# A change to a kernel

A Trainium2 kernel in raw Bass. Each change is traced through the code before it is run; then its result is given, and at the end why.

## The inputs

From the reference program:

~~~python
D_MODEL = 1024
BATCH = 1
SEQ = 1024
DEPTH = 1
N_ATT_HEADS = 4
QK_DIM = 64
V_DIM = 2 * QK_DIM
ATT_QK_WIDTH = N_ATT_HEADS * 2 * QK_DIM
ATT_WIDTH = N_ATT_HEADS * V_DIM
POOL_WINDOWS = (2, 4, 8, 16)
N_POOL_GROUPS = len(POOL_WINDOWS)
POOL_WIDTH = D_MODEL - ATT_WIDTH
POOL_GROUP_DIM = POOL_WIDTH // N_POOL_GROUPS
MIX_WIDTH = ATT_WIDTH + POOL_WIDTH
IN_WIDTH = 2 * ATT_QK_WIDTH + ATT_WIDTH + POOL_WIDTH
N_BUCKETS = 32
MAX_DISTANCE = 128
Q_BLOCK = 128
N_EXPERTS = 32
TOP_K = 4
D_FF = D_MODEL
SWIGLU_LIMIT = 7.0
SWIGLU_ALPHA = 1.702
EXPERT_BLOCK = 128
EPS = 1e-5
kernel_name = "hybrid_diffattn_pool_moe_encoder"
_drawn_inputs = setup_inputs
def setup_inputs(seed: int = 0) -> dict:
    key = jax.random.key(seed)
    ks = jax.random.split(key, 24)
    nrm = lambda k, shape, s: jax.random.normal(k, shape, jnp.float32) * s
    L, D, E, F = DEPTH, D_MODEL, N_EXPERTS, D_FF
    return {
        "x": nrm(ks[0], (BATCH, SEQ, D), 1.0),
        "rel_table": nrm(ks[1], (N_BUCKETS, N_ATT_HEADS), 0.5),
        "norm1": 1.0 + nrm(ks[2], (L, D), 0.05),
        "w_in": nrm(ks[3], (L, D, IN_WIDTH), D ** -0.5),
        "lambda_q1": nrm(ks[4], (L, QK_DIM), 0.1),
        "lambda_k1": nrm(ks[5], (L, QK_DIM), 0.1),
        "lambda_q2": nrm(ks[6], (L, QK_DIM), 0.1),
        "lambda_k2": nrm(ks[7], (L, QK_DIM), 0.1),
        "subln_g": 1.0 + nrm(ks[8], (L, V_DIM), 0.05),
        "w_pool": nrm(ks[9], (L, N_POOL_GROUPS, POOL_GROUP_DIM, POOL_GROUP_DIM), POOL_GROUP_DIM ** -0.5),
        "pool_scale": 1.0 + nrm(ks[10], (L, POOL_WIDTH), 0.1),
        "w_out": nrm(ks[11], (L, MIX_WIDTH, D), MIX_WIDTH ** -0.5),
        "norm2": 1.0 + nrm(ks[12], (L, D), 0.05),
        "w_router": nrm(ks[13], (L, D, E), D ** -0.5),
        "b_router": nrm(ks[14], (L, E), 0.01),
        "w_gate": nrm(ks[15], (L, E, D, F), D ** -0.5),
        "b_gate": nrm(ks[16], (L, E, F), 0.01),
        "w_up": nrm(ks[17], (L, E, D, F), D ** -0.5),
        "b_up": nrm(ks[18], (L, E, F), 0.01),
        "w_down": nrm(ks[19], (L, E, F, D), F ** -0.5),
        "b_down": nrm(ks[20], (L, E, D), 0.01),
        "final_norm": 1.0 + nrm(ks[21], (D,), 0.05),
    }
def setup_inputs(seed=0):
    import zlib
    import numpy as np
    out = dict(_drawn_inputs(seed))
    spreads = {}
    factors = {'b_router': 2.685, 'b_gate': 8.0, 'b_up': 22.55, 'b_down': 8.0}
    for name, (base, spread) in spreads.items():
        noise = np.random.default_rng([zlib.crc32(name.encode()), seed]).standard_normal(out[name].shape)
        drawn = base * np.exp(spread * noise) if base else spread * noise
        out[name] = __import__('jax').numpy.asarray(drawn.astype(out[name].dtype))
    for name, factor in factors.items():
        out[name] = (out[name] * factor).astype(out[name].dtype)
    return out
~~~

## The kernel

This version passes the check below. Parts that the changes do not touch are left out, as marked.

~~~python
import math
from contextlib import ExitStack
import concourse.bass as bass
from concourse import mybir
F32 = mybir.dt.float32
BF16 = mybir.dt.bfloat16
I32 = mybir.dt.int32
U32 = mybir.dt.uint32
ALU = mybir.AluOpType
ACT = mybir.ActivationFunctionType
AX_X = mybir.AxisListType.X
P = 128
SEQ = 1024
D = 1024
TT = SEQ // P
DT = D // P
HALF = 512
HEADS = 4
QK = 64
# ... lines 20 to 23 left out
BIAS_W = 1920
EXPERTS = 32
TOP_K = 4
CHUNK = 128
MAX_ITEMS = SEQ * TOP_K // CHUNK + EXPERTS
BLK = 256
UNIT = 4
KINDS = 3
TABLE = MAX_ITEMS + 3
ROW_SET = 8
ROW_SETS = EXPERTS // ROW_SET
# ... lines 35 to 41 left out
def encoder_kernel(nc, t, out):
    with ExitStack() as ctx:
        def sb(name, cols, dt=F32):
            return ctx.enter_context(nc.sbuf_tensor(name, [P, cols], dt))
        def sem(name):
            return ctx.enter_context(nc.semaphore(name))
# ... lines 48 to 50 left out
        X = sb("x", 8192)
        Z = sb("work", 19552)
        PS = ctx.enter_context(nc.psum_tensor("psum", [P, 8 * HALF], F32))
# ... lines 54 to 59 stand in the diff
        neglam = sb("neglam", 1)
        halfneg = sb("halfneg", UNIT)
# ... lines 62 to 97 left out
        prob = Z[:, 12352:12352 + SETS * 2048].rearrange("p (s m n) -> p s m n", s=SETS, m=2)
        aT = Z[:, 18528:19552].rearrange("p (k n) -> p k n", k=TT)
# ... lines 100 to 106 stand in the diff
        pick = Z[:, 6400:7424].rearrange("p (i k e) -> p i k e", i=TT, k=TOP_K)
        after = Z[:, 8448:8512].bitcast(BF16)
        ones = Z[:, 8512:8576].bitcast(BF16)
        onesf = Z[:, 8576:8704]
        diag = Z[:, 8704:8704 + 4 * TABLE]
# ... lines 112 to 117 left out
        parts_e = parts.rearrange("p (e i c) -> p e i c", e=EXPERTS, i=TT)
        parts_i = parts.rearrange("p (e i c) -> p i e c", e=EXPERTS, i=TT)
        taken = [9000]
        def small(cols):
            taken[0] += cols
            assert taken[0] <= 12288
            return Z[:, taken[0] - cols:taken[0]]
# ... lines 125 to 128 left out
        mask = small(128).bitcast(BF16).rearrange("p (i e) -> p i e", i=TT)
        over = small(7 * EXPERTS).rearrange("p (e c) -> p e c", e=EXPERTS)
        gate = small(32).rearrange("p (i k) -> p i k", i=TT)
        b_r, cnt, nit, endi, shift, onese, is_exp, ejunk, iota_e = (small(EXPERTS) for _ in range(9))
        gsum, ginv, iota_p, iota_t, missing, limits = (small(c) for c in (8, 8, 1, 1, 1, 7))
# ... lines 134 to 155 stand in the diff
        last_of, first = bounds[:, 0:TABLE], bounds[:, 2 * TABLE:]
        total = small(2)[0:1, :].bitcast(I32)
# ... lines 158 to 186 left out
        brep_d = nc.dram_tensor("bias_rows_repeated", [HEADS, P, 2048], F32)
# ... lines 188 to 244 left out
        s_lgt = sem("router_logits_ready")
        s_small2 = sem("router_in")
# ... lines 247 to 253 stand in the diff
        s_mask = sem("mask_ready")
        s_rank = sem("rank_psum")
        s_gex = sem("gate_shift_ready")
        s_ge = sem("gate_exp_ready")
# ... lines 258 to 267 stand in the diff
        s_accin = sem("residual_stored")
        s_found = sem("places_ready")
        s_dest = sem("dest_ready")
        s_gates = sem("gates_ready")
        s_parts = sem("parts_ready")
# ... lines 273 to 276 left out
        s_xtp = sem("rows_psum")
        s_xT = sem("xT_ready")
# ... lines 279 to 308 left out
        s_ldve = sem("last_item_step")
# ... lines 310 to 321 left out
        def proj_out(n):
            half, c = divmod(n, 16)
            cols = slice(half * HALF, (half + 1) * HALF)
# ... lines 325 to 335 left out
        def _(sp):
# ... lines 337 to 344 left out
            for dst, src in ((reltab, t["rel_table"]), (onehot, t["onehot"]),
                             (edge[:, :], t["edges"].partition_broadcast(P))):
                sp.dma_start(dst, src).then_inc(s_small, 16)
# ... lines 348 to 355 left out
            for h in range(HEADS):
                sp.wait_ge(s_proj, N_PROJ // 2 + 4 if h < 2 else N_PROJ)
                src = bass.AP(brep_d, h * P * 2048 + P - 1, [[2047, P], [1, BIAS_W]])
# ... lines 359 to 366 stand in the diff
            for n, name in enumerate(("b_gate", "b_up", "b_down")):
# ... lines 368 to 370 left out
            def load_gu(m, half, e):
                ks = slice(4 * half, 4 * half + 4)
                src = wgu_d[m][:, e, ks, :]
                if len(src.shape) == 4:
                    src = src.rearrange("p e k n -> p (e k) n")
                sp.dma_start(wgu[:, m, ks, :], src).then_inc(s_wk[half], 16)
            def load_dn(half, e):
                ks = slice(4 * half, 4 * half + 4)
                src = wdn_d[:, e, ks, :]
                if len(src.shape) == 4:
                    src = src.rearrange("p e k n -> p (e k) n")
                sp.dma_start(wdn[:, ks, :], src).then_inc(s_wk[2 + half], 16)
            def bias_rows(b):
                for part in range(3):
                    to = slice(32 * b + part, 32 * b + part + 3 * ROW_SET - 2, 3)
                    dst = brow_sets[to, :].rearrange("p (s n) -> p s n", s=ROW_SETS)
                    for m in range(2):
                        sp.dma_start(dst[:, :, m * BLK:(m + 1) * BLK], bsrc[part, b, :, :, m, :]).then_inc(s_browin, 16)
                    sp.dma_start(dst[:, :, HALF:], dsrc[part, b % 2]).then_inc(s_browin, 16)
# ... lines 390 to 414 left out
            n_items = sp.value_load(total[0:1, 0:1], min_val=EXPERTS, max_val=MAX_ITEMS)
# ... lines 416 to 431 left out
            kind = sp.value_load(items[0:1, bass.ds(n_items + (2 * TABLE - 1), 1)], min_val=0, max_val=KINDS - 1)
# ... lines 433 to 442 left out
        def _(pl):
            step = [0]
            def link(ins):
                step[0] += 1
                ins.then_inc(s_pl, 1)
                pl.wait_ge(s_pl, step[0])
# ... lines 449 to 464 left out
            for g in range(GROUPS):
                src = pT[:, g, :]
                lo, hi = 1, SEQ + 2 * PAD
                for r in range(g + 1):
                    dst = win[:, r % 2, :]
# ... lines 470 to 474 left out
                    src = dst
# ... lines 476 to 516 left out
            def gate_parts(i):
# ... lines 518 to 526 left out
                pl.tensor_copy(parts_i[:, i, :, 5], rest).then_inc(s_parts, 1)
                pl.wait_ge(s_parts, i + 1)
# ... lines 529 to 546 left out
            n_items = pl.value_load(total[0:1, 0:1], min_val=EXPERTS, max_val=MAX_ITEMS)
            with pl.Fori(0, MAX_ITEMS) as j:
                with pl.If(j < n_items - 1):
                    gather_rows(j + 2)
                    pl.wait_ge(s_yr, UNIT * j + 2 * UNIT)
                    pl.sem_inc(s_begin, 1)
                    for b in range(UNIT):
                        pl.indirect_dma_start(acc_d[:, :], bass.IndirectOffsetOnAxis(dest[:, b:b + 1], 0),
                                              yrow[:, b * BLK:(b + 1) * BLK], None,
                                              compute_op=ALU.add).then_inc(s_yst[b], 16)
                    for b in range(UNIT):
                        pl.wait_ge(s_yst[b], 16 * j + 16)
                    pl.sem_inc(s_added, 1)
            pl.wait_ge(s_xg, n_items * 16 + 16)
# ... lines 561 to 567 stand in the diff
                                      bass.IndirectOffsetOnAxis(dest[:, b:b + 1], 0)).then_inc(s_ylast, 16)
            for lo, hi in ((0, 2), (2, 4), (4, 8)):
                pl.wait_ge(s_fss, hi)
                link(pl.tensor_scalar(fms[:, lo:hi], fsum[:, lo:hi], 1.0 / D, EPS, ALU.mult, ALU.add))
# ... lines 572 to 583 left out
        def _(act):
            for dst, src in ((grows[0:8, :], t["norm1"][0].rearrange("(a n) -> a n", n=P)),
# ... lines 586 to 588 left out
                act.dma_start(dst, src).then_inc(s_grows, 16)
# ... lines 590 to 594 left out
            for n in range(0, N_PROJ, 2):
# ... lines 596 to 607 left out
                dst, scale = proj_out(n)
# ... lines 609 to 693 left out
            def move_xT(n, q):
                act.wait_ge(s_xtp, 2 * n + (q + 1))
                act.activation(xT[:, 4 * q:4 * q + 4, :].rearrange("p k c -> p (k c)"), bank(7),
                               ACT.Copy).then_inc(s_xT, 1)
            def choose(e, of_set):
                act.activation(brow, brow_sets[:, of_set], ACT.Copy, scale=of_place[:, e]).then_inc(s_chosen, 1)
# ... lines 700 to 704 left out
            n_items = act.value_load(total[0:1, 0:1], min_val=EXPERTS, max_val=MAX_ITEMS)
            act.sem_inc(s_yr, UNIT)
            act.sem_inc(s_added, 1)
            act.sem_inc(s_aTm, 1)
            def sigmoid(j, b):
                act.wait_ge(s_gu, UNIT * j + b + 1)
                act.activation(sig[:, b, :], bank(b, BLK), ACT.Sigmoid, scale=ALPHA).then_inc(s_sig, 1)
# ... lines 712 to 720 left out
            with act.Fori(0, MAX_ITEMS) as j:
                with act.If(j < n_items - 1):
# ... lines 723 to 731 left out
                    move_xT(j + 1, 1)
# ... lines 733 to 739 stand in the diff
                                       scale=dgate[:, b:b + 1]).then_inc(s_yr, 1)
            last = act.value_load(total[0:1, 1:2], min_val=EXPERTS - 1, max_val=MAX_ITEMS - 1)
            move_xT(n_items, 0)
# ... lines 743 to 747 left out
            act.wait_ge(s_k03, n_items)
# ... lines 749 to 764 left out
        def _(dve):
            step = [0]
            def link(ins):
                step[0] += 1
                ins.then_inc(s_dve, 1)
                dve.wait_ge(s_dve, step[0])
# ... lines 771 to 773 left out
            dve.tensor_scalar(subg[:, :], gains[:, 20:21], 1.0 - LAM_INIT, None, ALU.mult).then_inc(s_gains, 1)
# ... lines 775 to 801 left out
            def proj_moves(half):
                for n in range(half * 16 + 1, half * 16 + 16, 2):
                    dve.wait_ge(s_proj, n + 1)
                    dst, scale = proj_out(n)
# ... lines 806 to 823 left out
            def logits(u, m):
# ... lines 825 to 835 left out
                at = (TT - 1 - i) * P
# ... lines 837 to 859 left out
            def residual(i):
                for q in range(2):
                    n = 2 * i + q
                    dve.wait_ge(s_y1, n + 1)
                    part = xv[:, i, q * HALF:(q + 1) * HALF]
# ... lines 865 to 867 left out
            def norm_rows(i):
# ... lines 869 to 874 left out
                dve.scalar_tensor_tensor(xn[:, i % 2, :], xv[:, i, :], rstd[:, i:i + 1], gain2, ALU.mult,
                                         ALU.mult).then_inc(s_xn, 1)
            def top_k(i):
                dve.wait_ge(s_rsum, i + 1)
                dve.tensor_tensor(logit[:, i, :], bank(6 + i % 2, EXPERTS, P), b_r, ALU.add).then_inc(s_lgt, 1)
# ... lines 880 to 885 left out
                with nc.allow_low_precision(reason="sums of one 1 at most"):
                    dve.tensor_reduce(mask[:, i, :], pick[:, i, :, :].rearrange("p k e -> p e k"), AX_X,
                                      ALU.add).then_inc(s_mask, 1)
                dve.tensor_scalar(gate[:, i, :], top[:, i, 0:TOP_K], top[:, i, 0:1], None,
                                  ALU.subtract).then_inc(s_gex, 1)
            def finish_gates(i):
                dve.wait_ge(s_ge, i + 1)
                link(dve.reciprocal(ginv[:, i:i + 1], gsum[:, i:i + 1]))
                dve.tensor_scalar(gate[:, i, :], gate[:, i, :], ginv[:, i:i + 1], None, ALU.mult).then_inc(s_gates, 1)
            def split_bias(n):
                src, cols = brows[:, n * D:(n + 1) * D], slice(n * D, (n + 1) * D)
# ... lines 897 to 900 left out
                dve.tensor_copy(biasp[0:EXPERTS, cols], src).then_inc(s_split, 1)
                dve.wait_ge(s_split, 5 * n + 1)
                dve.tensor_tensor(brest, src, biasp[0:EXPERTS, cols], ALU.subtract).then_inc(s_split, 1)
                dve.wait_ge(s_split, 5 * n + 2)
                dve.tensor_copy(bmid, brest).then_inc(s_split, 1)
                dve.tensor_copy(biasp[EXPERTS:2 * EXPERTS, cols], brest).then_inc(s_split, 1)
# ... lines 907 to 909 left out
                last = dve.tensor_copy(biasp[2 * EXPERTS:3 * EXPERTS, cols], brest)
                if n == 2:
# ... lines 912 to 919 stand in the diff
                if i < TT:
# ... lines 921 to 930 left out
            dve.scalar_tensor_tensor(slot[:, :, :], bank(5, TT * EXPERTS).rearrange("p (i e) -> p i e", i=TT), 1.0,
                                     mask[:, :, :], ALU.add, ALU.mult).then_inc(s_slot, 1)
# ... lines 933 to 935 left out
            def item_slots(chain, e, n):
                own = slot[:, :, e].rearrange("p i e -> p (i e)")
                chain(dve.scalar_tensor_tensor(col, own, last_of[:, n], own, ALU.is_le, ALU.mult))
                chain(dve.tensor_scalar(col, col, first[:, n], None, ALU.subtract))
# ... lines 940 to 975 stand in the diff
            link(dve.tensor_scalar(nit, nit, 1.0, None, ALU.add))
            link(dve.tensor_tensor_scan(endi, onese, nit, 0.0, ALU.mult, ALU.add))
            link(dve.scalar_tensor_tensor(shift, endi, -float(CHUNK), cnt, ALU.mult, ALU.add))
            link(dve.tensor_scalar(is_exp, endi, iota_p, None, ALU.is_le))
            link(dve.tensor_reduce(of_p[:, 0:1], is_exp, AX_X, ALU.add))
# ... lines 981 to 986 left out
            link(dve.scalar_tensor_tensor(of_p[:, 2:3], of_p[:, 1:2], 97.0, less, ALU.is_lt, ALU.add))
            link(dve.tensor_scalar(of_p[:, 3:4], of_p[:, 1:2], 1.0 - CHUNK, 1.0, ALU.add, ALU.max))
            for n in range(4):
                dve.tensor_scalar(diag[:, n * TABLE:(n + 1) * TABLE], ident[:, 0:TABLE], of_p[:, n:n + 1], None,
                                  ALU.mult).then_inc(s_diag, 1)
# ... lines 992 to 1024 stand in the diff
                dve.tensor_scalar(ucl[:, b, :], bank(b, BLK, BLK), LIMIT + 1.0, 1.0 - LIMIT, ALU.min,
                                  ALU.max).then_inc(s_ucl, 1)
                dve.tensor_tensor(gact[:, b, :], bank(b, BLK), sig[:, b, :], ALU.mult).then_inc(s_sg, 1)
                dve.wait_ge(s_ucl, UNIT * j + b + 1)
                dve.wait_ge(s_sg, UNIT * j + b + 1)
                dve.scalar_tensor_tensor(hid[:, b, :], gact[:, b, :], ACT_LIMIT, ucl[:, b, :], ALU.min,
                                         ALU.mult).then_inc(s_hid, 1)
            with dve.Fori(0, MAX_ITEMS) as j:
                with dve.If(j < n_items - 1):
                    local = [0]
                    def chain(ins):
                        local[0] += 1
# ... lines 1037 to 1068 stand in the diff
            for i in range(TT):
                dve.wait_ge(s_frs, i + 1)
                dve.scalar_tensor_tensor(xv[:, i, :], xv[:, i, :], frs[:, i:i + 1], gfin, ALU.mult,
                                         ALU.mult).then_inc(s_fo, 1)
            dve.wait_ge(s_dps, n_items)
            dve.wait_ge(s_ylast, 16 * UNIT)
            for b in range(UNIT):
                dve.scalar_tensor_tensor(yrow[:, b * BLK:(b + 1) * BLK], bank(4 + b // 2, BLK, (b % 2) * BLK),
                                         dgate[:, b:b + 1], ylast[:, b * BLK:(b + 1) * BLK], ALU.mult,
                                         ALU.add).then_inc(s_fy, 1)
            dve.wait_ge(s_glast, 32)
# ... lines 1080 to 1086 stand in the diff
                dve.scalar_tensor_tensor(yrow[:, b * BLK:(b + 1) * BLK], yrow[:, b * BLK:(b + 1) * BLK], lrs[:, b:b + 1],
                                         glast[:, b * BLK:(b + 1) * BLK], ALU.mult, ALU.mult).then_inc(s_lo, 1)
        @block.tensor
        def _(pe):
# ... lines 1091 to 1156 left out
            def scores(u):
# ... lines 1158 to 1160 left out
                for c in range(2):
                    for m in range(2):
                        rows = slice(m * QK, (m + 1) * QK)
# ... lines 1164 to 1225 left out
            def router(i):
# ... lines 1227 to 1229 left out
                for r in range(2):
                    for c in range(4):
                        at = (6 + i % 2) * HALF
                        mm = pe.matmul(PS[32 * c:32 * c + 32, at:at + P], w_r[:, 4 * r + c, :],
                                       h2T[:, i % 2, 4 * r + c, :], start=(r == 0), stop=(r == 1))
                mm.then_inc(s_rops, 1)
            def router_sum(i):
                pe.wait_ge(s_rpart, i + 1)
# ... lines 1238 to 1244 stand in the diff
                    if i == 2:
                        xn_transposes(0)
# ... lines 1247 to 1264 left out
            pe.wait_ge(s_x1, 2 * TT)
            rank(TT - 1).then_inc(s_rank, 1)
# ... lines 1267 to 1304 stand in the diff
            second = pe.value_load(items[0:1, 1:2], min_val=0, max_val=EXPERTS - 1)
# ... lines 1306 to 1319 stand in the diff
            third_expert = pe.alloc_register("third_expert")
            pe.reg_load(next_tokens, items[0:1, TABLE:TABLE + 1])
            pe.reg_load(loaded_expert, items[0:1, 0:1])
# ... lines 1323 to 1326 left out
            def item(j, e, e2, tokens):
                def bias(b):
# ... lines 1329 to 1335 left out
                    cols = P if tokens == 128 else 64 if b < 2 else 32
# ... lines 1337 to 1340 left out
                def gate_up_32(b, ks):
                    for k in ks:
                        for c in range(4):
                            out = PS[32 * c:32 * c + 32, b * HALF:(b + 1) * HALF].rearrange("p (m n) -> p m n", m=2)[:, :, 0:P]
                            at = b * HALF + c * P
                            mm = pe.matmul(out, xT[:, k, 0:32], wgu[:, :, k, at:at + P], start=False, stop=(k == DT - 1))
                    return mm
                def gate_up(b, ks):
                    if tokens == 32:
                        return gate_up_32(b, ks)
                    lo, cols, groups = (0, P, 1) if tokens == 128 else (0, 64, 2) if b < 2 and tokens > 32 else \
# ... lines 1352 to 1365 left out
                def down_bias():
# ... lines 1367 to 1376 left out
                    if tokens in (32, 96):
                        at = 4 * HALF + (2 * BLK if tokens == 96 else 0)
# ... lines 1379 to 1405 left out
                def down_rest():
                    pe.wait_ge(s_aTm, UNIT * j + 2 + 2)
                    at = 4 * HALF + 2 * BLK
# ... lines 1409 to 1418 left out
                def down_32(b, blocks=range(4)):
                    pe.wait_ge(s_aTm, UNIT * j + b + 2)
                    pe.wait_ge(s_wk[2 + b], 16 * e + 16)
                    for c in blocks:
                        for h in range(4):
                            mm = pe.matmul(PS[32 * h:32 * h + 32, 4 * HALF:4 * HALF + BLK],
                                           actT[:, 2 * b, 32 * c:32 * c + 32],
# ... lines 1426 to 1435 stand in the diff
                pe.wait_ge(s_hid, UNIT * j + UNIT)
                if tokens == 32:
                    pe.sem_inc(s_pbegin, 1)
# ... lines 1439 to 1442 left out
                mm.then_inc(s_k03, 1)
# ... lines 1444 to 1454 stand in the diff
                def hidden(b):
                    transposes(b).then_inc(s_htp, 1 if b < units - 1 else UNIT - b)
                def next_item():
                    pe.reg_load(next_tokens, items[0:1, bass.ds(j + (TABLE + 1), 1)])
                    pe.reg_load(loaded_expert, items[0:1, bass.ds(j + 1, 1)])
                    pe.reg_alu(next_expert, loaded_expert, 0, ALU.max)
                    pe.reg_load(third_expert, items[0:1, bass.ds(j + 3, 1)])
                if tokens == 32:
# ... lines 1463 to 1468 stand in the diff
                    down_32(0, range(0, 2))
# ... lines 1470 to 1472 left out
                if tokens == 64:
# ... lines 1474 to 1479 stand in the diff
                    down_64(0, 0)
# ... lines 1481 to 1483 left out
                    down_64(1, 1).then_inc(s_dps, 1)
# ... lines 1485 to 1490 stand in the diff
                    hidden(1)
                    rows(1)
# ... lines 1493 to 1498 left out
                    down_rest().then_inc(s_dps, 1)
# ... lines 1500 to 1505 stand in the diff
                    gate_up_ends(3)
                    next_item()
                    hidden(2)
                    rows(1)
# ... lines 1510 to 1520 left out
            def run_item(tokens):
                with here(f"experts_{tokens}"):
                    j = pe.snap(turn, min_val=0, max_val=MAX_ITEMS - 1)
                    e = pe.snap(next_expert, min_val=0, max_val=EXPERTS - 1)
                    e2 = pe.snap(third_expert, min_val=0, max_val=EXPERTS - 1)
# ... lines 1526 to 1547 left out
def kernel(**inputs):
# ... lines 1549 to 1558 left out
    at = np.concatenate([np.arange(8), np.arange(SEQ - 8, SEQ)])
    edges = []
    for w in (2, 4, 8, 16):
        lo, hi = np.maximum(at - w // 2, 0), np.minimum(at - w // 2 + w - 1, SEQ - 1)
        edges.append(1.0 / (hi - lo + 1))
    edges = np.concatenate(edges)[None, :].astype(np.float32)
    p, b = np.arange(P)[:, None], np.arange(UNIT)[None, :]
# ... lines 1566 to 1577 stand in the diff
    share[:, :, 0, UNIT] = EPS
# ... lines 1579 to 1594 left out
~~~

## The check

Each version is built for the chip and then run in the instruction-level simulator with its race detector on. The run must end, and the outputs must be finite and agree with the reference within bounds. A version can fail by a data race, a semaphore race, a deadlock, NaN or inf, wrong values, a read of memory that it has not written, or a refusal by the build. The simulator fills memory that was never written with NaN and refuses most reads of bytes that still belong to an earlier tile.

## Change 1, to the kernel above

~~~diff
--- before.py
+++ after.py
@@ -54,6 +54,11 @@
         xv = X[:, :].rearrange("p (t d) -> p t d", t=TT)
         def bank(b, n=HALF, at=0):
             return PS[:, b * HALF + at:b * HALF + at + n]
+        def index_out(b):
+            return bank(b, CHUNK, BLK)
+        rows_out, next_out = bank(6, 3, 400), bank(7, 1)
+        second_rows_out = bank(5, 3, 400)
+        places_out = bank(6, 2 * UNIT, 408).rearrange("p (b c) -> p b c", c=2)
         ident = sb("ident", P)
         gains = sb("gains", 24)
         subg = sb("subg", 1)
@@ -100,7 +105,6 @@
         xn = Z[:, 0:2048].rearrange("p (b n) -> p b n", b=2)
         h2T = Z[:, 2048:4096].rearrange("p (b k n) -> p b k n", b=2, k=DT)
         w_r = Z[:, 4096:4352].rearrange("p (k e) -> p k e", k=DT)
-        spreadf = Z[:, 4352:5120]
         gain2 = Z[:, 5120:6144]
         junk2 = Z[:, 7424:8448]
         rparts = Z[:, 6144:6400].rearrange("p (b c) -> p b c", b=2)
@@ -134,22 +138,22 @@
         of_p, ofc, less = (small(c) for c in (4, 1, 1))
         iota_c = small(CHUNK)
         pickT = small(512).bitcast(BF16).rearrange("p (i c) -> p i c", i=TT)
-        gpick = Z[:, taken[0] - 512:taken[0] - 512 + TOP_K * EXPERTS].rearrange("p (k e) -> p k e", k=TOP_K)
+        gpick = small(TOP_K * EXPERTS).rearrange("p (k e) -> p k e", k=TOP_K)
         pick0 = small(512).bitcast(BF16).rearrange("p (i c) -> p i c", i=TT)
-        spread = small(384).bitcast(BF16).rearrange("p (r c) -> p r c", r=6)
+        sel = small(8).bitcast(BF16)
+        parts_own = small(24).bitcast(BF16).rearrange("p (i c) -> p i c", i=TT)
         onesb = small(64).bitcast(BF16)
         col = small(8)
         idx = small(1).bitcast(U32)
-        new, empty, keep0 = small(1), small(1), small(1)
-        idxb = small(4).bitcast(BF16)
-        found = small(8).rearrange("p (a b) -> p a b", a=2)
-        lost = small(4)
-        later, nextitem = small(8), small(8)
+        new, empty = small(1), small(1)
+        parts_now, parts_next = (small(CHUNK // 2).bitcast(BF16) for _ in range(2))
+        found, lost, later = small(4), small(4), small(8)
         dest = small(4).bitcast(U32)
         dgate = small(4)
-        tables = small(24 + 2 * EXPERTS)
+        tables = small(40 + 2 * EXPERTS)
         place, away, of_row = tables[:, 0:12], tables[:, 12:24], tables[:, 24:24 + EXPERTS]
         of_place = tables[:, 24 + EXPERTS:24 + 2 * EXPERTS]
+        sel_rows = tables[:, 24 + 2 * EXPERTS:]
         items = small(3 * TABLE)[0:1, :].bitcast(I32)
         ends = small(EXPERTS)[0:1, :].bitcast(I32)
         bounds = Z[:, 17536:17536 + 3 * TABLE]
@@ -247,7 +251,7 @@
         s_gain2 = sem("second_gain_in")
         s_brow = sem("bias_in_rows")
         s_tabin = sem("tables_in")
-        s_spread = sem("spread_ready")
+        s_sel = sem("selection_ready")
         s_split = sem("bias_parts_step")
         s_biasp = sem("bias_parts_ready")
         s_c2 = sem("router_constants_ready")
@@ -258,10 +262,11 @@
         s_tab = sem("tables_ready")
         s_wk = sems("weights_in", 4)
         s_pick = sem("pick_ready")
+        s_own = sem("expert_parts_ready")
         s_ips0 = sem("first_rows_psum")
         s_ips = sem("index_psum")
         s_idxb = sem("index_parts_ready")
-        s_rps = sem("spread_psum")
+        s_gps2 = sem("next_rows_psum")
         s_idx = sem("index_ready")
         s_xg = sem("rows_gathered")
         s_begin = sem("indirect_begun")
@@ -359,8 +364,7 @@
                 sp.dma_start(bias[:, h, :], src).then_inc(s_bias[h], 16)
             sp.dma_start(w_out[:, :, :], t["w_out"][0].rearrange("(c p) n -> p c n", p=P)).then_inc(s_wout, 16)
             sp.wait_ge(s_o, UNITS)
-            sp.dma_start(tables[:, :], t["tables"][:, 0:24 + 2 * EXPERTS]).then_inc(s_tabin, 16)
-            sp.dma_start(spreadf, t["tables"][:, 24 + 2 * EXPERTS:]).then_inc(s_tabin, 16)
+            sp.dma_start(tables[:, :], t["tables"]).then_inc(s_tabin, 16)
             sp.dma_start(gain2, t["norm2"].partition_broadcast(P)).then_inc(s_gain2, 16)
             sp.dma_start(w_r[:, :, :], t["w_router"][0].rearrange("(k p) e -> p k e", p=P)).then_inc(s_small2, 16)
             sp.dma_start(b_r, t["b_router"][0:1, :].partition_broadcast(P)).then_inc(s_small2, 16)
@@ -561,7 +565,7 @@
             pl.wait_ge(s_k03, n_items)
             pl.sem_inc(s_begin, 1)
             pl.memset(lsq[:, UNIT:UNIT + 1], 1.0).then_inc(s_one, 1)
-            pl.wait_ge(s_dest, n_items + 1)
+            pl.wait_ge(s_dest, n_items)
             pl.sem_inc(s_begin, 1)
             for b in range(UNIT):
                 pl.indirect_dma_start(ylast[:, b * BLK:(b + 1) * BLK], None, acc_d[:, :],
@@ -733,7 +737,7 @@
                     move_hidden(j, 3)
                     act.wait_ge(s_biased, j + 1)
                     choose(bass.ds(follower, 1), bass.ds(follower // ROW_SET * (2 * HALF), 2 * HALF))
-                    act.wait_ge(s_dest, j + 2)
+                    act.wait_ge(s_dest, j + 1)
                     act.wait_ge(s_dps, j + 1)
                     for b in range(UNIT):
                         act.activation(yrow[:, b * BLK:(b + 1) * BLK], bank(4 + b // 2, BLK, (b % 2) * BLK), ACT.Copy,
@@ -912,8 +916,8 @@
                     last.then_inc(s_biasp, 1)
             dve.wait_ge(s_small2, 32)
             dve.wait_ge(s_c2, 10)
-            dve.wait_ge(s_tabin, 32)
-            dve.tensor_copy(spread.rearrange("p r c -> p (r c)"), spreadf).then_inc(s_spread, 1)
+            dve.wait_ge(s_tabin, 16)
+            dve.tensor_copy(sel, sel_rows).then_inc(s_sel, 1)
             for i in range(TT + 2):
                 if 1 <= i < TT:
                     norm_rows(i - 1)
@@ -940,36 +944,29 @@
             def compare(dst=pickT):
                 dve.tensor_tensor(dst, iota_c.unsqueeze(1).to_broadcast([P, TT, CHUNK]),
                                   col.unsqueeze(2).to_broadcast([P, TT, CHUNK]), ALU.is_equal).then_inc(s_pick, 1)
+            def own_parts(e):
+                return dve.tensor_copy(parts_own.rearrange("p i c -> p (i c)"),
+                                       parts_e[:, e, :, :].rearrange("p e i c -> p (e i c)"))
             def row_numbers(chain, src):
-                chain(dve.tensor_reduce(new, src, AX_X, ALU.add))
-                chain(dve.scalar_tensor_tensor(empty, new, 1.0, missing, ALU.is_lt, ALU.mult))
-                chain(dve.scalar_tensor_tensor(new, new, -1.0, empty, ALU.add, ALU.add))
+                chain(dve.scalar_tensor_tensor(empty, src, 1.0, missing, ALU.is_lt, ALU.mult))
+                chain(dve.scalar_tensor_tensor(new, src, -1.0, empty, ALU.add, ALU.add))
                 dve.tensor_copy(idx, new).then_inc(s_idx, 1)
-            def index_parts(n):
-                src = bank(5 if isinstance(n, int) and n == 1 else 6, 6, BLK)
-                if isinstance(n, int) and n == 0:
-                    dve.tensor_scalar(idxb[:, 0:6], src, keep0, None, ALU.mult).then_inc(s_idxb, 1)
-                else:
-                    dve.tensor_copy(idxb[:, 0:6], src).then_inc(s_idxb, 1)
-                dve.wait_ge(s_idxb, n + 1)
-            def places(chain, n, kind):
-                dve.wait_ge(s_rps, n + 1)
-                src = PS[:, bass.ds(kind * 24 + (6 * HALF + BLK + 8), 24)]
-                chain(dve.tensor_reduce(found.rearrange("p a b -> p b a"),
-                                        src.rearrange("p (b a c) -> p b a c", b=UNIT, a=2), AX_X, ALU.add))
-                chain(dve.scalar_tensor_tensor(lost, found[:, 0, :], 1.0, away[:, bass.ds(kind * 4, 4)],
+            def first_row_numbers(src):
+                link(dve.tensor_reduce(new, src, AX_X, ALU.add))
+                row_numbers(link, new)
+            def places(chain, kind):
+                chain(dve.scalar_tensor_tensor(lost, places_out[:, :, 0], 1.0, away[:, bass.ds(kind * 4, 4)],
                                                ALU.is_lt, ALU.mult))
-                chain(dve.scalar_tensor_tensor(found[:, 0, :], found[:, 0, :], float(UNIT),
+                chain(dve.scalar_tensor_tensor(found, places_out[:, :, 0], float(UNIT),
                                                place[:, bass.ds(kind * 4, 4)], ALU.mult, ALU.add))
-                chain(dve.tensor_tensor(later[:, 0:4], found[:, 0, :], lost, ALU.add))
-                dve.tensor_copy(later[:, 4:8], found[:, 1, :]).then_inc(s_found, 1)
-                dve.wait_ge(s_found, n + 1)
+                dve.tensor_tensor(later[:, 0:4], found, lost, ALU.add).then_inc(s_found, 1)
+                dve.tensor_copy(later[:, 4:8], places_out[:, :, 1]).then_inc(s_found, 1)
             compare(pick0)
             finish_gates(TT - 1)
             dve.wait_ge(s_rank, 2)
             link(dve.tensor_copy(cnt, bank(4, EXPERTS)))
             dve.wait_ge(s_ips0, 1)
-            row_numbers(link, bank(6, 3, BLK))
+            first_row_numbers(rows_out)
             link(dve.tensor_tensor(over, cnt.unsqueeze(2).to_broadcast([P, EXPERTS, 7]),
                                    limits.unsqueeze(1).to_broadcast([P, EXPERTS, 7]), ALU.is_gt))
             link(dve.tensor_reduce(nit, over, AX_X, ALU.add))
@@ -992,33 +989,30 @@
             dve.tensor_copy(ends, endi[0:1, :]).then_inc(s_tab, 1)
             link(dve.tensor_copy(total[0:1, 0:1], endi[0:1, EXPERTS - 1:EXPERTS]))
             link(dve.tensor_scalar(total[0:1, 1:2], endi[0:1, EXPERTS - 1:EXPERTS], -1.0, None, ALU.add))
-            def shift_places(n):
-                dve.tensor_copy(nextitem, later).then_inc(s_dest, 1)
-                dve.wait_ge(s_dest, n + 1)
             dve.wait_ge(s_tps, 1)
             dve.tensor_copy(items, PS[0:1, 3 * HALF:3 * HALF + 3 * TABLE]).then_inc(s_tab, 1)
             dve.tensor_copy(bounds, bank(3, 3 * TABLE, TABLE)).then_inc(s_tab, 1)
             dve.wait_ge(s_tab, 3)
             dve.sem_inc(s_hid, UNIT)
-            link(dve.tensor_scalar(keep0, iota_p, last_of[:, 0:1], None, ALU.is_lt))
+            dve.sem_inc(s_found, 2)
             e1 = dve.value_load(items[0:1, 1:2], min_val=0, max_val=EXPERTS - 1)
             item_slots(link, bass.ds(e1, 1), slice(1, 2))
+            compare()
+            dve.wait_ge(s_ips0, 2)
+            first_row_numbers(second_rows_out)
             dve.wait_ge(s_parts, TT)
-            compare()
+            own_parts(bass.ds(e1, 1)).then_inc(s_own, 1)
             dve.wait_ge(s_ips, 1)
-            index_parts(0)
+            dve.scalar_tensor_tensor(parts_now, iota_c, last_of[:, 0:1], index_out(6), ALU.is_lt,
+                                     ALU.mult).then_inc(s_idxb, 1)
             dve.wait_ge(s_ips, 2)
-            dve.wait_ge(s_rps, 1)
-            index_parts(1)
-            row_numbers(link, idxb[:, 0:3])
-            kind0 = dve.value_load(items[0:1, 2 * TABLE:2 * TABLE + 1], min_val=0, max_val=KINDS - 1)
-            places(link, 0, kind0)
-            shift_places(0)
+            dve.tensor_copy(parts_next, index_out(4)).then_inc(s_idxb, 1)
             e2 = dve.value_load(items[0:1, 2:3], min_val=0, max_val=EXPERTS - 1)
             item_slots(link, bass.ds(e2, 1), slice(2, 3))
+            own_parts(bass.ds(e2, 1)).then_inc(s_own, 1)
             compare()
             LOOP0 = step[0]
-            PER = 11
+            PER = 8
             n_items = dve.value_load(total[0:1, 0:1], min_val=EXPERTS, max_val=MAX_ITEMS)
             def unit(j, b):
                 dve.wait_ge(s_sig, UNIT * j + b + 1)
@@ -1037,32 +1031,40 @@
                         ins.then_inc(s_dve, 1)
                         dve.wait_ge(s_dve, j * PER + (LOOP0 + local[0]))
                     e3 = dve.value_load(items[0:1, bass.ds(j + 3, 1)], min_val=0, max_val=EXPERTS - 1)
-                    kind = dve.value_load(items[0:1, bass.ds(j + (2 * TABLE + 1), 1)], min_val=0, max_val=KINDS - 1)
-                    places(chain, j + 1, kind)
+                    kind = dve.value_load(items[0:1, bass.ds(j + 2 * TABLE, 1)], min_val=0, max_val=KINDS - 1)
+                    dve.wait_ge(s_ips, j + 3)
+                    places(chain, kind)
+                    chain(dve.tensor_copy(parts_now, parts_next))
+                    dve.tensor_copy(parts_next, index_out(6)).then_inc(s_idxb, 1)
                     for b in range(UNIT):
+                        unit(j, b)
                         if b == 0:
-                            dve.wait_ge(s_ips, j + 3)
-                            index_parts(j + 2)
-                        unit(j, b)
-                    dve.wait_ge(s_xtp, 2 * j + 3)
-                    row_numbers(chain, idxb[:, 0:3])
+                            dve.wait_ge(s_gps2, j + 1)
+                            row_numbers(chain, next_out)
+                    dve.wait_ge(s_found, 2 * j + 4)
                     dve.wait_ge(s_added, j + 1)
-                    chain(dve.tensor_copy(dest, nextitem[:, 0:4]))
-                    chain(dve.tensor_copy(dgate, nextitem[:, 4:8]))
-                    shift_places(j + 1)
+                    chain(dve.tensor_copy(dest, later[:, 0:4]))
+                    dve.tensor_copy(dgate, later[:, 4:8]).then_inc(s_dest, 1)
                     item_slots(chain, bass.ds(e3, 1), bass.ds(j + 3, 1))
+                    own_parts(bass.ds(e3, 1)).then_inc(s_own, 1)
                     compare()
                     assert local[0] == PER
             last = dve.value_load(total[0:1, 1:2], min_val=EXPERTS - 1, max_val=MAX_ITEMS - 1)
-            dve.wait_ge(s_rps, n_items + 1)
-            dve.sem_inc(s_found, 1)
+            kind = dve.value_load(items[0:1, bass.ds(n_items + (2 * TABLE - 1), 1)], min_val=0, max_val=KINDS - 1)
+            ended = [0]
+            def last_step(ins):
+                ended[0] += 1
+                ins.then_inc(s_ldve, 1)
+                dve.wait_ge(s_ldve, ended[0])
+            dve.wait_ge(s_ips, n_items + 2)
+            places(last_step, kind)
+            dve.sem_inc(s_idxb, 1)
             unit(last, 0)
             unit(last, 1)
+            dve.wait_ge(s_found, 2 * n_items + 2)
             dve.wait_ge(s_added, n_items)
-            dve.tensor_copy(dest, nextitem[:, 0:4]).then_inc(s_ldve, 1)
-            dve.tensor_copy(dgate, nextitem[:, 4:8]).then_inc(s_ldve, 1)
-            dve.wait_ge(s_ldve, 2)
-            dve.sem_inc(s_dest, 1)
+            last_step(dve.tensor_copy(dest, later[:, 0:4]))
+            dve.tensor_copy(dgate, later[:, 4:8]).then_inc(s_dest, 1)
             unit(last, 2)
             unit(last, 3)
             dve.wait_ge(s_gfin, 16)
@@ -1080,7 +1082,7 @@
             dve.wait_ge(s_ltps, 1)
             dve.tensor_tensor(lprod, bank(7, 3 * (UNIT + 1)).unsqueeze(1).to_broadcast([P, UNIT, 3 * (UNIT + 1)]), share,
                               ALU.mult).then_inc(s_ldve, 1)
-            dve.wait_ge(s_ldve, 3)
+            dve.wait_ge(s_ldve, ended[0] + 1)
             dve.tensor_reduce(ltot, lprod, AX_X, ALU.add).then_inc(s_lms, 1)
             dve.wait_ge(s_lrs, 1)
             for b in range(UNIT):
@@ -1238,7 +1240,7 @@
                 pe.matmul(bank(6 + i % 2, EXPERTS, P), rparts[:, i % 2, :], of_row, start=True,
                           stop=True).then_inc(s_rsum, 1)
             pe.wait_ge(s_small2, 32)
-            pe.wait_ge(s_tabin, 32)
+            pe.wait_ge(s_tabin, 16)
             for i in range(2, TT + 2):
                 if i < TT:
                     out_proj(2 * i)
@@ -1267,38 +1269,30 @@
             for i in range(TT):
                 mm = pe.matmul(bank(4, EXPERTS), ones, mask[:, i, :], start=(i == 0), stop=(i == TT - 1))
             mm.then_inc(s_rank, 1)
-            def index(n, e, width=6, picks=pickT, at=6):
-                pe.wait_ge(s_pick, max(n, 0) + 1 if isinstance(n, int) else n + 1)
+            def first_rows(n, e, picks, dst):
+                pe.wait_ge(s_pick, n + 1)
                 for i in range(TT):
-                    mm = pe.matmul(bank(at, width, BLK), picks[:, i, :],
-                                   parts_e[:, e, i, 0:width].rearrange("p e c -> p (e c)"),
+                    mm = pe.matmul(dst, picks[:, i, :], parts_e[:, e, i, 0:3].rearrange("p e c -> p (e c)"),
                                    start=(i == 0), stop=(i == TT - 1))
-                return mm
+                mm.then_inc(s_ips0, 1)
+            def index(n, own=parts_own, picks=pickT, at=6):
+                pe.wait_ge(s_pick, n + 1)
+                if not isinstance(n, int) or n > 0:
+                    pe.wait_ge(s_own, n)
+                for r in range(2):
+                    for g in range(4):
+                        i = 4 * r + g
+                        mm = pe.matmul(index_out(at)[32 * g:32 * g + 6, :],
+                                       own[:, i, :], picks[:, i, :], start=(r == 0), stop=(r == 1))
+                mm.then_inc(s_ips, 1)
             def row_transposes(q):
                 for c in range(4):
                     k = 4 * q + c
                     mm = pe.transpose(bank(7, P, c * P), xg[:, k * P:(k + 1) * P], ident[:, :])
                 mm.then_inc(s_xtp, 1)
-            def spread_index(n):
-                pe.wait_ge(s_idxb, n + 1)
-                def rows(r, kind, b, reps=1):
-                    src = idxb[:, 0:6]
-                    if reps > 1:
-                        src = src.unsqueeze(1).to_broadcast([P, reps, 6])
-                    dst = bank(6, 6 * reps, BLK + 8 + 24 * kind + 6 * b)
-                    if reps > 1:
-                        dst = dst.rearrange("p (b c) -> p b c", b=reps)
-                    return pe.matmul(dst, spread[:, r, :], src, start=True, stop=True)
-                rows(0, 0, 0, 4)
-                rows(1, 1, 0, 2)
-                rows(4, 1, 2)
-                rows(5, 1, 3)
-                for b in range(UNIT):
-                    mm = rows(2 + b, 2, b)
-                mm.then_inc(s_rps, 1)
             pe.wait_ge(s_tokid, 3)
             pe.wait_ge(s_lgt, TT)
-            index(-1, slice(0, 1), 3, picks=pick0).then_inc(s_ips0, 1)
+            first_rows(0, slice(0, 1), pick0, rows_out)
             pe.wait_ge(s_diag, 4)
             pe.matmul(bank(3, 4 * TABLE), onesf, diag, start=True, stop=True).then_inc(s_tps, 1)
             pe.wait_ge(s_tab, 3)
@@ -1306,14 +1300,14 @@
             n_items = pe.value_load(total[0:1, 0:1], min_val=EXPERTS, max_val=MAX_ITEMS)
             pe.wait_ge(s_xg, 16)
             row_transposes(0)
-            pe.wait_ge(s_idx, 1)
-            pe.wait_ge(s_parts, TT)
-            index(0, slice(0, 1), picks=pick0).then_inc(s_ips, 1)
+            first_rows(1, bass.ds(second, 1), pickT, second_rows_out)
             pe.wait_ge(s_xT, 1)
             row_transposes(1)
-            index(1, bass.ds(second, 1), at=5).then_inc(s_ips, 1)
-            pe.wait_ge(s_spread, 1)
-            spread_index(0)
+            pe.wait_ge(s_parts, TT)
+            pe.wait_ge(s_sel, 1)
+            pe.wait_ge(s_idx, 1)
+            index(0, parts_e[:, 0, :, :], pick0)
+            index(1, at=4)
             next_tokens = pe.alloc_register("next_tokens")
             loaded_expert = pe.alloc_register("loaded_expert")
             next_expert = pe.alloc_register("next_expert")
@@ -1426,10 +1420,28 @@
                                            wdn[:, 4 * b + c, h * BLK:(h + 1) * BLK], start=False,
                                            stop=(4 * b + c == DT - 1))
                     return mm
+                def place_of(blocks, slots, cols):
+                    n = slots.stop - slots.start
+                    for g in range(P // n):
+                        mm = pe.matmul(places_out[n * g:n * g + n, blocks, :].rearrange("p b c -> p (b c)"),
+                                       parts_now[:, slots], sel[:, cols], start=True, stop=True)
+                    return mm
+                def own_places():
+                    if tokens == 128:
+                        mm = place_of(slice(0, 4), slice(0, 128), slice(0, 8))
+                    if tokens == 96:
+                        place_of(slice(0, 2), slice(0, 64), slice(0, 4))
+                        mm = place_of(slice(2, 4), slice(64, 96), slice(6, 10))
+                    if tokens == 64:
+                        mm = place_of(slice(0, 4), slice(0, 64), slice(4, 12))
+                    if tokens == 32:
+                        mm = place_of(slice(0, 4), slice(0, 32), slice(6, 14))
+                def next_rows():
+                    pe.wait_ge(s_idxb, j + 3)
+                    pe.wait_ge(s_xT, 2 * j + 3)
+                    pe.matmul(next_out, parts_next, sel[:, 0:1], start=True, stop=True).then_inc(s_gps2, 1)
                 units = 2 if tokens == 32 else {64: 2, 96: 3, 128: 4}[tokens]
                 pe.wait_ge(s_aTm, UNIT * j + 1)
-                pe.wait_ge(s_found, j + 1)
-                spread_index(j + 1)
                 pe.wait_ge(s_chosen, j + 1)
                 pe.wait_ge(s_xT, 2 * j + 1)
                 pe.wait_ge(s_wk[0], 32 * e + 32)
@@ -1444,11 +1456,15 @@
                 def rows(q):
                     if q == 0:
                         pe.wait_ge(s_xg, 16 * j + 32)
+                    if q == 1:
+                        pe.wait_ge(s_idx, j + 3)
                     pe.wait_ge(s_xT, 2 * j + 2 + q)
                     row_transposes(q)
                 rows(0)
-                pe.wait_ge(s_found, j + 2)
-                index(j + 2, bass.ds(e2, 1)).then_inc(s_ips, 1)
+                pe.wait_ge(s_idxb, j + 2)
+                pe.wait_ge(s_found, 2 * j + 2)
+                own_places()
+                index(j + 2)
                 pe.wait_ge(s_wk[1], 32 * e + 32)
                 def gate_up_ends(b):
                     gate_up(b, range(4, DT)).then_inc(s_gu, 1 if b < units - 1 else UNIT - b)
@@ -1463,6 +1479,7 @@
                     gate_up_ends(0)
                     gate_up_ends(1)
                     next_item()
+                    next_rows()
                     hidden(0)
                     rows(1)
                     down_bias()
@@ -1474,6 +1491,7 @@
                     gate_up_ends(0)
                     gate_up_ends(1)
                     next_item()
+                    next_rows()
                     hidden(0)
                     rows(1)
                     down_bias()
@@ -1485,6 +1503,7 @@
                 if tokens == 96:
                     gate_up_ends(0)
                     gate_up_ends(1)
+                    next_rows()
                     hidden(0)
                     gate_up_ends(2)
                     next_item()
@@ -1500,6 +1519,7 @@
                 if tokens == 128:
                     gate_up_ends(0)
                     gate_up_ends(1)
+                    next_rows()
                     hidden(0)
                     gate_up_ends(2)
                     hidden(1)
@@ -1566,12 +1586,13 @@
     halves = np.where(b < 2, 2 * (p // 64) + b, p // 32)
     block = np.stack([b + 0 * p, halves, p // 32 + 0 * b], 1)
     slots = np.stack([p + 0 * b, np.where(b < 2, p % 64, 32 * b + p % 32), 32 * b + p % 32], 1)
-    spread = np.stack([np.arange(P), np.arange(P) % 64] + [32 * n + np.arange(P) % 32 for n in range(UNIT)])
-    spread = (np.arange(P)[:, None, None] == spread[None, :, :]).reshape(P, 6 * P)
+    part = np.arange(P)[:, None] % 32
+    sel = np.concatenate([np.tile(np.concatenate([part < 3, (part >= 3) & (part < 6)], 1), (1, UNIT)),
+                          np.zeros((P, 2 * UNIT))], 1)
     of_row = np.arange(P)[:, None] % EXPERTS == np.arange(EXPERTS)[None, :]
     of_place = np.arange(P)[:, None] % EXPERTS // 3 == np.arange(EXPERTS)[None, :] % ROW_SET
     tables = np.concatenate([(block - UNIT).reshape(P, 12), (UNIT * (SEQ + slots) + UNIT).reshape(P, 12), of_row,
-                             of_place, spread], 1).astype(np.float32)
+                             of_place, sel], 1).astype(np.float32)
     same = np.concatenate([p % n == np.arange(P)[None, :] % n for n in (64, 32)], 1).astype(np.float32)
     gain = inputs["final_norm"].reshape(UNIT, BLK)[block.transpose(1, 0, 2)].reshape(KINDS * P, D)
     share = np.zeros((KINDS, UNIT, 3, UNIT + 1), np.float32)
~~~

### Trace

Step 1. Inventory, in diff order.
- Views: `index_out(b)` is columns 256..383 of a bank; `rows_out` bank 6 col 400, `second_rows_out` bank 5 col 400, `next_out` bank 7 col 0, `places_out` bank 6 cols 408..415. `spreadf` goes.
- Small buffers: `gpick` separate; `sel`, `parts_own`, `parts_now`, `parts_next` added; `spread`, `idxb`, `keep0`, `nextitem` removed; `tables` has 104 columns.
- Semaphores: `s_sel`, `s_own`, `s_gps2` added; `s_spread`, `s_rps` removed.
- SP: one tables load, so waits drop from 32 to 16.
- Pool and ACT: the `s_dest` thresholds drop by one.
- DVE: `own_parts`, `row_numbers`, `places`, prologue, loop (PER 8) and tail rewritten.
- PE: `first_rows`, a transposed `index`, `place_of`, `own_places`, `next_rows`; `rows(1)` gains a wait on `s_idx`.
- Host: `sel` replaces `spread`.

Step 2. Space and shapes. Change in `small` columns: +128 (gpick) -384 +8 +24 -1 -4 +128 -4 -8 +16 = -97, so the assert at 12288 still holds. `tables` is 12+12+32+32+16 = 104, and the host gives the same. `sel` has 8 pattern and 8 zero columns; `small(8)` as bf16 is 16. The slices reach column 14 at most.

Step 3. Meaning of `sel`. Each quadrant of `index_out` holds parts 0..2 and 3..5 in rows 32g..32g+5; even columns of `sel` sum the first three, odd ones the next three. For 96 tokens blocks 0,1 take cols 0:4 from slots 0:64, and blocks 2,3 take cols 6:10 (one real pair, one zero pair) from slots 64:96. For 64, cols 4:12 give two real blocks; for 32, cols 6:14 give one. That matches the host's `halves` and `slots`. Values stay exact, since each slot picks at most one bf16 entry.

Step 4. Rows 32g+6..32g+31 of `index_out` are not written by `index`, yet DVE copies all 128 partitions and PE multiplies them by 0. Would NaN enter? The NaN fill would still be there only if banks 4 and 6, columns 256..383, had never been written, and then the read itself could be refused. Earlier projection and attention stages use the banks, but their lines are left out; nothing printed shows a NaN there.

Step 5. Accumulation bits. `start` clears a bank within the written quadrants, as the Trainium skill's PSUM page states. `index` opens four groups, each in its own quadrant, and adds r=1 before any other bank 6 start. `own_places` precedes it on PE, whose matmuls complete in program order. No partial sum is lost.

Step 6. Picks and own parts. `s_pick`: pick0 1, e1 2, e2 3, trip j gives j+4. `index(n)` waits n+1. `s_own`: e1 1, e2 2, trip j gives j+3; `index(j+2)` waits j+2. DVE rewrites `pickT` and `parts_own` only after `s_ips` 2, then after j+3, so the previous index has finished. `compare()` before `s_parts` no longer overlaps `gpick`.

Step 7. Parts and places. `s_idxb` is 2 before the loop and j+3 after trip j. Item 0 waits 2 before `own_places`; item 5 waits 7, from trip 4, after the chained `parts_now` copy. `s_found` starts at 2 and gains 2 per trip; item j waits 2j+2, which closes the overwrite of `places_out`. The kind index `j + 2 * TABLE` is item j's own. Chained steps: 2 places, 1 parts_now, 2 row numbers, 1 dest, 2 item_slots = 8 = PER.

Step 8. `dest` and `dgate`. Trip j waits `s_added` j+1, so item j-1's adds are over; `s_dest` reaches j+1, which ACT waits for. The tail gives n, which Pool waits for. `later` is rewritten by the same engine after the chained dest copy and after the dgate copy, which the waits of the chained item_slots steps behind it cover. Neither threshold is short.

Step 9. Bank 7. `next_rows` waits `s_xT` 2j+3, the ACT move of the first half. Could this block ACT? The loop's first move is left out; the tail issues `move_xT(n_items, 0)` right after the load of `last`, so an early position in the loop is plausible. `rows(1)` overwrites column 0, which DVE reads as `next_out`; its new line `pe.wait_ge(s_idx, j + 3)` closes that read. For `idx`, `s_gps2` j+1 implies `rows(0)` saw `s_xg` 16j+32, so gather j+1 is complete before DVE rewrites it.

Step 10. Count `s_idx` through the whole run. The only printed increment is `dve.tensor_copy(idx, new).then_inc(s_idx, 1)` in `row_numbers`. Calls: `first_row_numbers(rows_out)` gives 1, `first_row_numbers(second_rows_out)` gives 2, and trip j gives j+3. Item 0 waits 3, met by trip 0. A middle item, j=10, waits 13, met by trip 10.

Step 11. The last item. With n = `n_items`, DVE's body runs under `dve.If(j < n_items - 1)`, so for j = 0..n-2, that is n-1 trips; `s_idx` ends at 2+(n-1) = n+1. For n = 40 that is 41. PE runs the item code for j = n-1 as well: DVE's tail `unit(last, ...)` and `wait_ge(s_dps, n_items)` need it, and ACT's tail moves `n_items` half 0. That item calls `rows(1)` with no condition in the printed branches, so it waits `s_idx` for (n-1)+3 = n+2 = 42.

Step 12. Does a tail supply the missing one? The DVE tail runs `places(last_step, kind)`, `dve.sem_inc(s_idxb, 1)`, two units, the dest and dgate copies, then the other two units: no `row_numbers` and no increment of `s_idx`. The `s_idxb` increment makes n+2 and lets `next_rows` through, so PE reaches `rows(1)`. The Pool tail increments `s_begin` and `s_one` only. ACT's tail is partly left out, but an old surplus increment there would have had no printed purpose: Pool's n+1 gathers match exactly n+1 row numbers. The same accounting on other semaphores closes: `s_pick` n+2, `s_own` n+1, `s_ips` n+2, `s_found` 2n+2.

Step 13. Consequence. PE stops at `rows(1)` of the last item, before `down_bias` or the final down products. `s_dps` stays short of n, so DVE waits at `dve.wait_ge(s_dps, n_items)` and the last item's output stores never come.

Step 14. Weighing. The NaN question of step 4 and ACT's order in step 9 rest on unseen lines. The `s_idx` shortage is in printed counts and occurs on every schedule, whatever n is. The forecast is a hang in the last item: PE waits for n+2 where only n+1 increments exist.

Verdict before the run: it deadlocks (chance of passing: 7 in 100).

### Result

The version deadlocked.

~~~text
DeadlockException: Deadlock detected!
simulate(): machine quiescent with 13 timeline(s) still parked — deadlock:
  The program has branches, so an instruction said to be still to come may never run.
  Core 0: PE is stuck at I-5333 (EventSemaphore, just before kernel.py:1291): index_ready (Sem197) is 48 and must be >= 49. Everything found on this core that adds to it has run; DVE I-2929 (TensorCopy, kernel.py:953) is the last in program order.
  Core 0: PL is stuck at I-863 (TensorScalarPtr, kernel.py:575): final_sumsq (Sem234) is 2 and must be >= 4. ACT I-1734 (Activation, kernel.py:724) would add 1, but comes 2 instructions after I-1731, where ACT is stuck; 5 more instructions wou
~~~

## Trying a fix

Step 11 found this fault, and step 12 the missing tail increment. PE's `index_ready` wait is `s_idx` in the last item's `rows(1)`: 48 is n+1 and 49 is n+2 for n = 47. DVE's tail must supply one increment, ordered after the earlier ones.

~~~diff
--- before.py
+++ after.py
@@ -1060,4 +1060,5 @@
             places(last_step, kind)
             dve.sem_inc(s_idxb, 1)
+            dve.sem_inc(s_idx, 1)
             unit(last, 0)
             unit(last, 1)
~~~

The tail increment makes `s_idx` n+2. DVE reads no `next_out` for the last item, so nothing is left unguarded. It follows the `s_ips` n+2 wait, and PE reaches that count only after the previous item's `rows(1)` counted n+1, so it cannot stand in for an `idx` copy still running. The risk is a second fault in the tail, which has not yet run to its end; the printed `s_dest`, `s_found` and `s_ldve` counts close. Chance of passing: 88 in 100.

The patched version passed the check.

The run confirms that the extra increment lets PE through and that the tail ends; on a chip the patched version was not run. The patch cures the fault. "DVE's tail must supply one increment" is too strong: Pool's tail, after `pl.wait_ge(s_xg, n_items * 16 + 16)`, would likely do as well, but the gathers' own wait on `s_idx` stands in left-out lines.

## Why change 1 failed

The deciding rule is the code's own count: a wait for at least a count needs that many increments on the path that runs, and a producer inside a shorter loop does not supply the last one. Before the change `rows(1)` had no such wait. After its first call, before the loop, `row_numbers` read `idxb`, an SBUF copy, so overwriting bank 7 could not harm it; the move of the row numbers to `next_out` made the wait necessary.

A chip would hang too (not run): the debugging page of the Trainium skill names unsatisfiable semaphore waits as a cause of hangs.

The trace in hindsight. The cause was reached. Steps 10 and 11 decided it.

Step 12, "The Pool tail increments `s_begin` and `s_one` only", is false: it also increments `s_ylast` by 16 per block and `s_pl` through `link`. Neither is `s_idx`.

Step 13, "DVE waits at `dve.wait_ge(s_dps, n_items)`", is likely false. Pool lacks final_sumsq 4, so DVE likely stops earlier, in the loop with `dve.wait_ge(s_frs, i + 1)`; the producer of `s_frs` is left out.

PE reaching the last item's `s_idx` wait settles step 9's doubt about ACT. The patched version's pass settles step 4's NaN doubt for the simulator. Both had rested on left-out lines.

To carry over. When a change adds a wait inside a body that also runs for the last item, count the producer's increments separately where the producer's loop stops one trip earlier, and check that some increment on the path that runs, such as one in its tail, supplies the last count, or that the last item skips the wait where it guards nothing.
